# Transformer block with two paged attentions and slotted top-two mixture of experts

A Trainium2 kernel in Tile, and a series of changes to it. Each change is traced through the code, then its result is given.

`Driver` interleaves Python generators: dense ones, such as `proj` and `up`, run in the order they were added, and streams such as `prompt_attn` and `down` resume by an estimated time. Projections use high and low F32R parts on the tensor engine, attention scores pass through PSUM banks, and cache pages arrive by indirect DMA. The 16 experts are handled as 8 pairs with `CAP` = 64 slots per expert; their 48 weight parts pass through four pools of 8, 5, 3 and 2 slots, token rows are gathered from `x2_d` into `xes`, and `combine` adds each pair's result into `x2`. `overflow` computes, under `tc.If(cnt > CAP)`, what did not fit into the slots, and `final_out` scales and stores the rows. The scheduler derives ordering from tile accesses and from hints such as `tc.issue_after`, and gives each tile its slot at its first write.

## The inputs

The reference program's inputs, by name, type and shape:

~~~text
x_prompt: float32 [1, 256, 1024]
x_sample: float32 [8, 4, 1024]
cache_sb_k: float32 [1, 20, 128, 8, 64]
cache_sb_v: float32 [1, 20, 128, 8, 64]
cache_moba_k: float32 [1, 20, 128, 8, 64]
cache_moba_v: float32 [1, 20, 128, 8, 64]
page_table: int32 [8, 2]
g_mix: float32 [1, 1024]
w_in: float32 [1, 1024, 5120]
w_proj_sb: float32 [1, 512, 1024]
w_proj_moba: float32 [1, 512, 1024]
w_out: float32 [1, 1024, 1024]
g_ffn: float32 [1, 1024]
w_router_group: float32 [1, 1024, 4]
b_router_group: float32 [1, 4]
w_router_expert: float32 [1, 1024, 16]
b_router_expert: float32 [1, 16]
w_expert_gate: float32 [1, 16, 1024, 256]
w_expert_up: float32 [1, 16, 1024, 256]
w_expert_down: float32 [1, 16, 256, 1024]
g_final: float32 [1024]
~~~

## The kernel

This version passes the check below. Parts that the changes do not touch are left out, as marked.

~~~python
from collections import deque
import numpy as np
import concourse.bass as bass
import concourse.tile as tile
from concourse import mybir
F32 = mybir.dt.float32
F32R = mybir.dt.float32r
BF16 = mybir.dt.bfloat16
I32 = mybir.dt.int32
AF = mybir.ActivationFunctionType
ALU = mybir.AluOpType
AX = mybir.AxisListType
PSUM = bass.MemoryType.PSUM
DRAM = bass.MemoryType.DRAM
D = 1024
NP_, NS = 256, 32
NT = NP_ + NS
NB, NQ = 8, 4
NH, HD = 8, 64
PAGE = 128
NPHYS = 20
NE, FE = 16, 256
CAP = 64
EPS = 1e-6
NEG = -1e30
BIG = 32768
TW = (128, 128, 32)
def const_blob():
# ... lines 29 to 51 left out
    cols["io64"] = np.tile(1 + np.arange(64)[None, :], (128, 1))
    cols["g4"] = np.tile(np.arange(16)[None, :] // 4, (128, 1))
    cols["io16"] = np.tile(np.arange(16)[None, :], (128, 1))
# ... lines 55 to 61 left out
BLOB, AT = const_blob()
TC_ARGS = {"schedule_with_timeline_sim": True}
RINGS = (8, 5, 3, 2)
class Driver:
    def __init__(self):
        self.now = 0.0
        self.dense = deque()
        self.streams = []
    def spawn(self, gen, delay=0.0):
        self.streams.append([self.now + delay, gen])
    def add(self, gen):
        self.dense.append(gen)
    def step_dense(self):
        while self.dense:
            try:
                self.now += next(self.dense[0])
                return True
            except StopIteration:
                self.dense.popleft()
        return False
    def run(self, drain_dense=True):
        while True:
            for st in self.streams:
                if st[0] <= self.now:
                    try:
                        cost, lat = next(st[1])
                        self.now += cost
                        st[0] = self.now + lat
                    except StopIteration:
                        self.streams.remove(st)
                    break
            else:
                if not self.streams and not drain_dense:
                    return
                if self.step_dense():
                    continue
                if not self.streams:
                    return
                self.now = min(st[0] for st in self.streams)
def build(tc, I, O):
    nc = tc.nc
    V = nc.vector
    mm = nc.tensor.matmul
    cst = tc.alloc_tile_pool(name="cst", bufs=1)
    gt = tc.alloc_tile_pool(name="gt", bufs=2)
    wr = tc.alloc_tile_pool(name="wr", bufs=3)
    wp = tc.alloc_tile_pool(name="wp", bufs=3)
    gx = tc.alloc_tile_pool(name="gx", bufs=1)
    gy = tc.alloc_tile_pool(name="gy", bufs=1)
    at = tc.alloc_tile_pool(name="at", bufs=1)
    ps = tc.alloc_tile_pool(name="ps", bufs=4, space=PSUM)
    dr = tc.alloc_tile_pool(name="dr", bufs=1, space=DRAM)
# ... lines 114 to 116 left out
    x2_d = dr.tile([NT, D + 4], F32, name="x2_d")
    NBUF = {"mm": 2, "at": 4, "ss": 1, "po": 1}
    def P(tag, name):
        return ps.tile([128, 512], F32, tag=tag, name=name, bufs=NBUF[tag])
    drv = Driver()
    xs = [at.tile([128, D], F32, tag="pg", name=f"xs{t}", bufs=5) for t in range(3)]
    blob = cst.tile([128, BLOB.shape[1]], F32, name="blob")
    gmix = cst.tile([128, 8], F32, name="gmix")
    ptb = cst.tile([128, 16], I32, name="ptb")
# ... lines 126 to 128 left out
    g8 = cst.tile([8, 128], F32, name="g8")
# ... lines 130 to 133 left out
    def cc(name):
        a, b = AT[name]
        return blob[:, a:b]
    ident = cc("ident")
    bfc = cst.tile([128, 128 * 3 + 4 * 2], BF16, name="bfc")
# ... lines 139 to 142 left out
    rst1 = cst.tile([128, 128 + NT], F32, name="rst1")
# ... lines 144 to 146 left out
    epst = cst.tile([128, 1], F32, name="epst")
    V.memset(epst, EPS)
    st = cst.tile([128, 3, 4], F32, name="st")
    def rstd_of(ss, out, n):
        nc.scalar.activation(out, ss, AF.Ln, bias=epst[:n], scale=1.0 / D)
        return nc.scalar.activation(out, out, AF.Exp, scale=-0.5)
    xT = [gt.tile([128, 4 * NT], F32, tag="xT", name=f"xT{i}").rearrange("p (k t) -> p k t", k=4) for i in range(2)]
    xTh = gy.tile([128, 8, NT], F32R, tag="th", name="xTh")
    xTl = gy.tile([128, 8, NT], F32R, tag="tl", name="xTl")
    rb = cst.tile([128, NT], F32, name="rb")
    rb8 = cst.tile([128, NT], F32, name="rb8")
    xsrc = [xs[0], xs[1], xs[2][0:32]]
    def warm(n, w):
        pt = P("mm", "warm")
        for _ in range(n):
            mm(pt[:, 0:w], ones[:, 0:128], rst1[:, 0:w], start=True, stop=True)
    raws, ring_after, later = {}, {}, {}
    def startup():
# ... lines 165 to 167 left out
        dg = [at.tile([128, 128], F32, tag="t2", name=f"dg{t}", bufs=5) for t in range(3)]
        junk = at.tile([128, D], F32, tag="pg", name="junk", bufs=5)
        pvs, xgs, xgt = [], [], []
        def place(i):
            kk, t = divmod(i, 3)
            return slice(4 * kk, 4 * kk + 4), slice(t * 128, t * 128 + TW[t]), TW[t]
        def square(t):
            n = TW[t]
            nc.scalar.activation(junk[:n], xsrc[t], AF.Square, accum_out=st[:n, t, 0:1])
            rstd_of(st[:n, t, 0:1], st[:n, t, 1:2], n)
        def diag(t):
            n = TW[t]
            V.tensor_scalar_mul(dg[t][:n, 0:n], ident[:n, 0:n], st[:n, t, 1:2])
        def keep_raw(i):
            ks, cols, n = place(i)
            V.tensor_copy(xT[i // 3][:, :, cols], pvs[i])
        def mul(i):
            ks, cols, n = place(i)
            if i < 3:
                xgt.append(at.tile([128, 1040], F32, tag="KT", name=f"xg{i}", bufs=4)[:, 0:1024].rearrange("p (k t) -> p k t", k=8))
            xgs.append(xgt[i % 3][:, ks, :])
            V.tensor_mul(xgs[i][:, :, 0:n], pvs[i], gmix[:, ks, None].broadcast_to([128, 4, n]))
        def high(i):
            ks, cols, n = place(i)
            nc.scalar.copy(xTh[:, ks, cols], xgs[i][:, :, 0:n])
        def low(i, eng):
            ks, cols, n = place(i)
            eng.tensor_sub(xTl[:, ks, cols], xgs[i][:, :, 0:n], xTh[:, ks, cols].bitcast(F32))
# ... lines 196 to 215 left out
        h = wp.tile([128, 8, 128], F32R, tag="wh", name="hi4")
# ... lines 217 to 222 left out
        l = wp.tile([128, 8, 128], F32R, tag="wl", name="li4")
# ... lines 224 to 237 left out
        pidx = cst.tile([128, NB], I32, name="pidx")
# ... lines 239 to 262 left out
    def raw(key, src, shape=(8, 256)):
        if key not in raws:
            t = wr.tile([128, *shape], F32, tag="raw", name=f"raw{key}")
# ... lines 266 to 275 left out
    def split_h(src, name, shape=(8, 128)):
        h = wp.tile([128, *shape], F32R, tag="wh", name=f"h{name}")
        nc.scalar.copy(h, src)
        return h
    def split_l(src, h, name, shape=(8, 128)):
        l = wp.tile([128, *shape], F32R, tag="wl", name=f"l{name}")
        V.tensor_sub(l, src, h.bitcast(F32))
        return l
    def split(src, name, shape=(8, 128)):
        if name in splits:
            return splits[name]
        h = split_h(src, name, shape)
        return h, split_l(src, h, name, shape)
    def held(h, l, mh, ml, o, ks=None):
        n = len(mh)
        ks = ks or range(n)
        for k in ks:
            mm(o, h[:, k, :], mh[k], start=(k == 0), stop=False)
            mm(o, h[:, k, :], ml[k], start=False, stop=False)
            yield 247.0
        for k in ks:
            mm(o, l[:, k, :], mh[k], start=False, stop=(k == n - 1))
            if k % 2:
                yield 247.0
    def ks_of(t, n):
        return [t[:, k, :] for k in range(n)]
    w_in = I["w_in"].rearrange("(k p) c -> p k c", p=128)
    def g1(ct, fin):
        c = ct // 2
        r = raw(f"i{c}", w_in[:, :, c * 256:(c + 1) * 256])
        with tc.issue_after(first[0].ins), tc.issue_after(first[1].ins):
            h, l = split(r[:, :, (ct % 2) * 128:(ct % 2) * 128 + 128], f"i{ct}")
        pt = P("mm", f"g{ct}")
        yield from held(h, l, ks_of(xTh, 8), ks_of(xTl, 8), pt[:, 0:NT])
        fin(pt[:, 0:NT])
    oT = [gy.tile([128, 4, NT], F32, name=f"oT{x}") for x in range(2)]
    gates = {}
    pad = []
    for i in range(3):
        t = at.tile([128, 384], F32, name=f"pad{i}")
# ... lines 316 to 318 left out
    S = [dict(), dict()]
    for x in range(2):
        S[x]["kT"] = at.tile([128, 4, NT], F32, tag="kT", name=f"kT{x}", bufs=2)
        S[x]["qT"] = at.tile([128, 4, NT], F32, tag="qT", name=f"qT{x}", bufs=2)
        S[x]["vn"] = at.tile([128, 3, 512], F32, tag="vn", name=f"vn{x}", bufs=2)
        S[x]["left"] = 12
    names = [("p_sbk", "p_sbv", "s_sbk", "s_sbv"), ("p_mk", "p_mv", "s_mk", "s_mv")]
    def store(dp, ds, j, nt):
        js = slice(j * 128, (j + 1) * 128)
        nc.sync.dma_start(O[dp].rearrange("(t p) c -> p t c", p=128)[:, :, js], nt[:, 0:2, :])
        nc.sync.dma_start(O[ds][:, js], nt[0:32, 2, :])
    def done(x):
        S[x]["left"] -= 1
        if S[x]["left"] == 0:
            drv.spawn(prompt_attn(x), (0.0, 500.0)[x])
            start_sample(x)
    def start_sample(x):
        if S[x]["left"] or (x == 1 and "through" not in S[0]):
            return
        Qb = at.tile([128, 4, NB, NH, NQ], F32, tag="Qb", name=f"Qb{x}")
        nc.gpsimd.memset(Qb, 0.0)
        for j in range(4):
            for s in range(2):
                nc.gpsimd.tensor_copy(Qb[64 * s:64 * s + 64, j, :, 2 * j + s, :],
                                      S[x]["qT"][64 * s:64 * s + 64, j, 256:NT].rearrange("p (b q) -> p b q", q=NQ))
        S[x]["Qb"] = Qb
        drv.spawn(sample_attn(x), (3904.0, 3300.0)[x])
    def to_nat(src, name):
        pt = P("at", f"nt{name}")
        pv = pt[:, 0:384].rearrange("p (t c) -> p t c", t=3)
        for t in range(3):
            nc.tensor.transpose(pv[:, t, :], src[:, t * 128:(t + 1) * 128], ident)
        return pv
    def k_plain(x, j):
        kT = S[x]["kT"]
        pt = P("at", f"ntk{x}{j}")
        pv = pt[:, 0:384].rearrange("p (t c) -> p t c", t=3)
        for t in range(3):
            nc.tensor.transpose(pv[:TW[t], t, :], kT[:, j, t * 128:t * 128 + TW[t]], ident)
        nt = at.tile([128, 3, 128], F32, tag="nat", name=f"nk{x}{j}", bufs=4)
        nc.any.tensor_copy(nt[:, 0:2, :], pv[:, 0:2, :])
        nc.any.tensor_copy(nt[0:32, 2, :], pv[0:32, 2, :])
        store(names[x][0], names[x][2], j, nt)
        done(x)
        yield 270.0, 0.0
    def v_plain(x, j, src):
        pv = to_nat(src, f"v{x}{j}")
        vn = S[x]["vn"][:, :, j * 128:(j + 1) * 128]
        nc.any.tensor_copy(vn, pv)
        store(names[x][1], names[x][3], j, vn)
        done(x)
        yield 330.0, 0.0
# ... lines 371 to 373 left out
    def roped(x, j, src, isq):
        pv = to_nat(src, f"r{isq}{j}")
        nt = at.tile([128, 3, 128], F32, tag="nat", name=f"nr{isq}{j}", bufs=4)
        nc.any.tensor_copy(nt, pv)
        v = nt.rearrange("p t (h d) -> p t h d", d=HD)
        a = at.tile([128, 3, 2, 16], F32, tag="ra", name=f"ra{isq}{j}", bufs=2)
        b = at.tile([128, 3, 2, 16], F32, tag="rb", name=f"rb{isq}{j}", bufs=2)
        G = nc.vector
# ... lines 382 to 384 left out
        G.tensor_add(v[:, :, :, 0:16], a, b)
        if not isq:
            store(names[x][0], names[x][2], j, nt)
        yield 330.0, 5271.0
        pt = P("at", f"rt{isq}{j}")
        for t in range(3):
            n = TW[t]
            nc.tensor.transpose(pt[:, t * 128:t * 128 + n], nt[:n, t, :], ident[:n, :n])
        if isq:
            V.tensor_scalar_mul(S[x]["qT"][:, j, :], pt[:, 0:NT], 0.125)
        else:
            nc.any.tensor_copy(S[x]["kT"][:, j, :], pt[:, 0:NT])
        done(x)
        yield 270.0, 0.0
    def next_pad():
        npad[0] += 1
        return pad[npad[0] % 3]
    def fin_k0(j):
        def fin(o):
            i = V.tensor_mul(S[0]["kT"][:, j, :], o, rb)
            if j == 0:
                first.append(i)
            with tc.issue_after(i.ins):
                for n in later[j]:
                    later["f"](n)
            drv.spawn(k_plain(0, j), 1620.0)
        return fin
    def fin_q0(j):
        def fin(o):
            V.tensor_mul(S[0]["qT"][:, j, :], o, rb8)
            done(0)
        return fin
    def fin_v(x, j):
        def fin(o):
            t = next_pad()
            V.tensor_mul(t[:, 0:NT], o, rb)
            drv.spawn(v_plain(x, j, t), 926.0)
        return fin
    def fin_r(x, j, isq):
        def fin(o):
            t = next_pad()
            V.tensor_mul(t[:, 0:NT], o, rb)
            drv.spawn(roped(x, j, t, isq), 712.0)
        return fin
    def fin_g(i):
        def fin(o):
            g = gx.tile([128, NT], F32, tag="g", name=f"gate{i}", bufs=18)
            V.tensor_mul(g, o, rb)
            gates[i] = g
        return fin
    def soft_sb(sc, w, resets, name):
        t = at.tile([128, 384], F32, tag="t1", name=f"t1{name}", bufs=2)
        nc.scalar.activation(t[:, :w], sc, AF.Abs)
        nc.scalar.activation(t[:, :w], t[:, :w], AF.Exp, scale=-1.0)
        nc.scalar.activation(t[:, :w], t[:, :w], AF.Ln, bias=1.0)
        s = at.tile([128, 384], F32, tag="t2", name=f"t2{name}", bufs=5)
        V.scalar_tensor_tensor(s[:, :w], sc, 0.0, t[:, :w], op0=ALU.max, op1=ALU.add)
        V.tensor_tensor_scan(out=t[:, :w][:, ::-1], data0=resets[:, ::-1], data1=s[:, :w][:, ::-1],
                             initial=0.0, op0=ALU.mult, op1=ALU.add)
        V.tensor_sub(s[:, :w], sc, t[:, :w])
        nc.scalar.activation(s[:, :w], s[:, :w], AF.Exp)
        return s
    last_exp = {}
    def soft_mx(sc, segs, name):
        s = at.tile([128, 384], F32, tag="t2", name=f"p{name}", bufs=5)
        m = at.tile([128, 4], F32, tag="m", name=f"m{name}", bufs=4)
        for i, (a, b) in enumerate(segs):
            V.tensor_reduce(m[:, i:i + 1], sc[:, a:b], axis=AX.X, op=ALU.max, negate=True)
            last_exp[name[0] == "s"] = nc.scalar.activation(s[:, a:b], sc[:, a:b], AF.Exp, bias=m[:, i:i + 1],
                                                            accum_out=m[:, 2 + i:3 + i])
        ns = len(segs)
        V.reciprocal(m[:, 2:2 + ns], m[:, 2:2 + ns])
        for i, (a, b) in enumerate(segs):
            V.tensor_scalar_mul(s[:, a:b], s[:, a:b], m[:, 2 + i:3 + i])
        return s
    def prompt_attn(x):
        msk = strictb if x == 0 else inclb
        kT, qT, vn = S[x]["kT"], S[x]["qT"], S[x]["vn"]
        wgt, t0 = {}, {}
        lat = 20529.0 if x == 0 else 8702.0
        def score(h):
            j, lo = h // 2, 64 * (h % 2)
            q, k = qT[lo:lo + 64, j, :], kT[lo:lo + 64, j, :]
            pt = P("at", f"sc{x}{h}")
            mm(pt[:, 0:128], q[:, 0:128], k[:, 0:128], start=True, stop=False)
            mm(pt[:, 0:128], identb, msk, start=False, stop=True)
            mm(pt[:, 128:384], q[:, 128:256], k[:, 0:256], start=True, stop=False)
            mm(pt[:, 256:384], identb, msk, start=False, stop=True)
            if x == 0:
                wgt[h] = soft_sb(pt[:, 0:384], 384, rst, f"{x}{h}")
            else:
                wgt[h] = soft_mx(pt, [(0, 128), (128, 384)], f"{x}{h}")
        for i in range(5):
            if i < 4:
                score(2 * i)
                yield 800.0, (1266.0, 3412.0)[x]
                score(2 * i + 1)
                t0[i] = drv.now + 800
                yield 800.0, 0.0
            if i == 0:
                continue
            j = i - 1
            wait = max(0.0, t0[j] + lat - drv.now)
            if wait:
                yield 0.0, wait
            aT = []
            for h in (2 * j, 2 * j + 1):
                pa = P("at", f"pa{x}{h}")
                for c in range(3):
                    nc.tensor.transpose(pa[:, c * 128:(c + 1) * 128], wgt[h][:, c * 128:(c + 1) * 128], ident)
                aT.append(wgt[h])
                nc.any.tensor_copy(aT[-1], pa[:, 0:384])
                yield 330.0, 0.0
            yield 0.0, (1080.0, 928.0)[x]
            po = P("po", f"po{x}{j}")
            for c in range(2):
                for s in range(2):
                    h = 2 * j + s
                    mm(po[64 * s:64 * s + 64, 128 * c:256], vn[:, c, h * 64:(h + 1) * 64],
                       aT[s][:, 256 * c:256 + 128 * c], start=(c == 0), stop=(c == 1))
            nc.any.tensor_copy(oT[x][:, j, 0:256], po[:, 0:256])
            yield 640.0, (1110.0, 200.0)[x]
    def pages(src, b, name):
        t = at.tile([128, 1024], F32, tag="pg", name=name, bufs=5)
        nc.gpsimd.indirect_dma_start(out=t, out_offset=None, in_=src,
                                     in_offset=bass.IndirectOffsetOnAxis(ap=pidx[:, b:b + 1], axis=0),
                                     bounds_check=NPHYS * PAGE // 2 - 1, oob_is_err=False)
        return t.rearrange("p (c d) -> p c d", c=2)
    def sample_attn(x):
        ck, cv = (I["cache_sb_k"], I["cache_sb_v"]) if x == 0 else (I["cache_moba_k"], I["cache_moba_v"])
        kT, vn, Qb = S[x]["kT"], S[x]["vn"], S[x]["Qb"]
        for G in range(2):
            pt = P("ss", f"ss{x}{G}")
            KT = []
            for bb in range(4):
                b = 4 * G + bb
                kp = pages(ck, b, f"kp{x}{b}")
                kt = at.tile([128, 1040], F32, tag="KT", name=f"KT{x}{b}", bufs=4).rearrange("p (j t) -> p j t", j=4)
# ... lines 523 to 546 left out
            own = at.tile([128, 8, 4], F32, tag="own", name=f"own{x}{G}", bufs=2)
# ... lines 548 to 560 left out
            om = at.tile([128, 512], F32, tag="om", name=f"om{x}{G}")
# ... lines 562 to 590 left out
    gz = tc.alloc_tile_pool(name="gz", bufs=1)
    xm = tc.alloc_tile_pool(name="xm", bufs=1, side="right")
    x2 = xm.tile([128, 3, D + 4], F32, name="x2")
# ... lines 594 to 597 left out
    oTh = [gz.tile([128, 4, NT], F32R, name="oTh0"), gy.tile([128, 4, NT], F32R, tag="th", name="oTh1")]
    oTl = [gz.tile([128, 4, NT], F32R, name="oTl0"), gy.tile([128, 4, NT], F32R, tag="tl", name="oTl1")]
    def split_o(x):
        nc.scalar.copy(oTh[x], oT[x])
        V.tensor_sub(oTl[x], oT[x], oTh[x].bitcast(F32))
# ... lines 603 to 605 left out
    def proj(x, c4):
        r = raw(f"p{x}{c4 // 2}", wpr[x][:, :, c4 // 2 * 512:c4 // 2 * 512 + 512], (4, 512))
        h, l = split(r[:, :, c4 % 2 * 256:c4 % 2 * 256 + 256], f"p{x}{c4}", (4, 256))
        for i in range(2):
# ... lines 610 to 621 left out
            mh[ct] = gx.tile([128, NT], F32R, tag="g", name=f"mh{ct}", bufs=18)
            nc.scalar.copy(mh[ct], gates[ct])
            ml[ct] = gx.tile([128, NT], F32R, tag="g", name=f"ml{ct}", bufs=18)
            last_ml[ct] = V.tensor_sub(ml[ct], gates[ct], mh[ct].bitcast(F32))
    wro = xm.tile([128, 8, 24], F32, name="wro")
# ... lines 627 to 629 left out
    gffn = xm.tile([128, 8], F32, name="gffn")
    nc.sync.dma_start(gffn, I["g_ffn"].rearrange("(k p) -> p k", p=128))
    V.tensor_mul(wro, wro, gffn[:, :, None].broadcast_to([128, 8, 24]))
    br = xm.tile([128, 24], F32, name="br")
# ... lines 634 to 636 left out
    gpk = xm.tile([128, 8], F32, name="gpk")
# ... lines 638 to 640 left out
    trib = xm.tile([128, 128], BF16, name="trib")
    nc.gpsimd.tensor_copy(trib, cc("tri"))
    onesb = xm.tile([128, 128], BF16, name="onesb")
    nc.gpsimd.memset(onesb, 1.0)
    tokf = cc("tok").rearrange("p (t c) -> p t c", c=2)
    tokb = xm.tile([128, 3, 2], BF16, name="tokb")
    nc.gpsimd.tensor_copy(tokb, tokf)
    def out_weights(dt):
        c = dt // 2
        r = raw(f"o{c}", w_out[:, :, c * 256:(c + 1) * 256])
        return split(r[:, :, (dt % 2) * 128:(dt % 2) * 128 + 128], f"o{dt}")
# ... lines 652 to 665 left out
    def outp(dt):
        h, l = out_weights(dt)
        o = P("at" if dt % 2 else "mm", f"o{dt}")[:, 0:NT]
        yield from held(h, l, mh, ml, o)
        residual(dt, o)
    def residual(dt, o):
        xt = xT[dt // 4][:, dt % 4, :]
        V.tensor_add(xt, o, xt)
        sx = rb8 if dt else rb
        sq = nc.scalar.activation(sx, xt, AF.Square)
        if dt == 1:
            with tc.issue_after(sq.ins):
                nc.scalar.preload_act_table_set("natural_log_exp_and_others")
        if 0 < dt < 7:
            nc.gpsimd.tensor_add(rb, rb, sx)
        drv.spawn(back(dt, xt, sx), 900.0)
    def rows_out(cs):
        nc.sync.dma_start(x2_d[0:NP_, cs].rearrange("(t p) c -> p t c", p=128), x2[:, 0:2, cs])
        return nc.sync.dma_start(x2_d[NP_:NT, cs], x2[0:32, 2, cs])
    def sum_squares(sx, last):
        for t in range(3):
            n = TW[t]
            mm(lgp[:n, 72 + t:73 + t], sx[:, t * 128:t * 128 + n], ones[:, 0:1], start=False, stop=last,
               skip_group_check=True)
    def natural(t, c, copy=nc.scalar.copy):
        n = TW[t]
        pb = P("at", f"bk{t}{c}")
        for k in range(4):
            nc.tensor.transpose(pb[:n, k * 128:(k + 1) * 128], xT[c][:, k, t * 128:t * 128 + n], ident)
        copy(x2[:n, t, c * 512:(c + 1) * 512], pb[:n])
    def back(dt, xt, sx):
        if dt == 7:
            natural(0, 0, V.tensor_copy)
            sum_squares(rb, False)
        for t in range(3):
            n = TW[t]
            mm(lgp[:n, t * 24:(t + 1) * 24], xt[:, t * 128:t * 128 + n], wro[:, dt, :], start=(dt == 0 and t == 0),
               stop=(dt == 7), skip_group_check=True)
        if dt == 7:
            sum_squares(sx, True)
        yield 400.0, 0.0
    rings = [tc.alloc_tile_pool(name="ring0", bufs=RINGS[0], side="right")]
    W = {}
    parts = [(pr, kind, i) for pr in range(8) for kind in (0, 1, 2) for i in range(2)]
    def ring_part(n):
        pr, kind, i = parts[n]
        slot, r = n % sum(RINGS), 0
        while slot >= RINGS[r]:
            slot -= RINGS[r]
            r += 1
        e = 2 * pr + i
        t = rings[r].tile([128, 2048], F32, tag="raw" if r == 2 else "w", name=f"w{pr}{kind}{i}")
        if kind == 2:
            W[pr, kind, i] = t.rearrange("p (k d) -> p k d", k=2)
            return [(W[pr, kind, i], I["w_expert_down"][e].rearrange("(p k) d -> p k d", k=2))]
        w = W[pr, kind, i] = t.rearrange("p (k f) -> p k f", k=4)
        ks = slice(4 * kind, 4 * kind + 4)
        return [(w[:, :, 0:256], I["w_expert_gate"][e].rearrange("(p k) f -> p k f", k=8)[:, ks, :]),
                (w[:, :, 256:512], I["w_expert_up"][e].rearrange("(p k) f -> p k f", k=8)[:, ks, :])]
    nload = [0]
    def ring_loads(n, eng=nc.sync):
        for _ in range(n):
            for dst, src in ring_part(nload[0]):
                eng.dma_start(dst, src)
            nload[0] += 1
    ring_after.update({"p00": 2, "p01": 1, "p10": 1, "p11": 1, "o0": 0, "o1": 2, "o2": 3, "o3": 3})
    for x in range(2):
        for c4 in range(4):
            drv.add(proj(x, c4))
    drv.run()
    gz.release()
    gy.release()
    rings += [tc.alloc_tile_pool(name="ring1", bufs=RINGS[1], side="right"), wr]
    drv.add(outp01())
    for dt in range(2, 8):
        drv.add(outp(dt))
    drv.run()
    ring_loads(RINGS[2])
    gx.release()
    wp.release()
    wk = tc.alloc_tile_pool(name="wk", bufs=1)
    rings.append(tc.alloc_tile_pool(name="ring3", bufs=RINGS[3], side="right"))
    mo = tc.alloc_tile_pool(name="mo", bufs=1)
    def s3(name, *dims, dt=F32):
        return mo.tile([128, 3, *dims], dt, name=name)
    def bc(ap, *dims):
        return ap.broadcast_to([128, 3, *dims])
# ... lines 753 to 755 left out
    xes = [wk.tile([128, D + 4], F32, name=f"xe{i}") for i in range(3)]
    for i in range(3):
        nc.gpsimd.memset(xes[(i + 1) % 3], 0.0)
    ioi = mo.tile([128, 384], I32, tag="PT", name="ioi")
    nc.gpsimd.iota(ioi, pattern=[[1, 384]], base=0, channel_multiplier=0)
    io384 = wk.tile([128, 384], F32, name="io384")
# ... lines 762 to 791 left out
    OH = [s3("OH0", 16), s3("OH1", 16)]
# ... lines 793 to 807 left out
    oh0 = mo.tile([128, 3, 2, CAP], F32, tag="PT", name="oh0")
    onehot = [mo.tile([128, 16, CAP], BF16, tag="y" + "hhl"[t], name=f"oneh{t}", bufs=2) for t in range(3)]
    inv = wk.tile([128, 8], I32, name="inv")
    invf = wk.tile([128, 8], F32, name="invf")
    i1 = mo.tile([128, 8], F32, name="i1")
# ... lines 813 to 816 left out
    def mark(t, e0, e1):
        V.tensor_tensor(onehot[t][:, e0:e1, :], posm[:, t, e0:e1, None].broadcast_to([128, e1 - e0, CAP]),
                        cc("io64")[:, None, :].broadcast_to([128, e1 - e0, CAP]), op=ALU.is_equal)
    def slots_of(t, pr):
        if pr == 0:
            return oh0[:TW[t], t].rearrange("p e s -> p (e s)")
        return onehot[t][:TW[t], 2 * pr:2 * pr + 2, :].rearrange("p e s -> p (e s)")
    def index_mm(p0, p1):
        for pr in range(p0, p1):
            for t in range(3):
                mm(piv[:, pr, :], slots_of(t, pr), (tokb if pr else tokf)[:TW[t], t, :], start=(t == 0), stop=(t == 2))
    def index(p0, p1):
        rs = slice(p0, p1)
        V.tensor_scalar(i1[:, rs], piv[:, rs, 1], float(BIG), None, op0=ALU.add)
        V.tensor_add(inv[:, rs], piv[:, rs, 0], i1[:, rs])
        V.tensor_add(invf[:, rs], piv[:, rs, 0], i1[:, rs])
    def fetch(pr):
        return nc.gpsimd.indirect_dma_start(out=xes[1 + pr % 2], out_offset=None, in_=x2_d[:, :],
                                            in_offset=bass.IndirectOffsetOnAxis(ap=inv[:, pr:pr + 1], axis=0),
                                            bounds_check=NT - 1, oob_is_err=False)
    xe0 = {}
    def pick_mm(kk):
        xe0[kk] = P("at", f"xe0{kk}")
        for t in range(3):
            n = TW[t]
            for k in range(4):
                mm(xe0[kk][:, k * 128:(k + 1) * 128], x2[:n, t, 4 * kk + k:D:8], slots_of(t, 0), start=(t == 0 and k == 0), stop=(t == 2),
                   skip_group_check=True)
    def pick(kk):
        ks = slice(4 * kk, 4 * kk + 4)
        V.tensor_mul(xeTs[0][:, ks, :], xe0[kk].rearrange("p (k t) -> p k t", k=4), gpk[:, ks, None].broadcast_to([128, 4, 128]))
# ... lines 848 to 854 left out
    mxc = mo.tile([128, 1], F32, name="mxc")
    mxi = mo.tile([128, 1], I32, name="mxi")
    wsl = wk.tile([128, 8], F32, name="wsl")
# ... lines 858 to 877 left out
    xeTs[0] = gt.tile([128, 4 * NT], F32, tag="xT", name="xeT0")[:, 0:D].rearrange("p (k t) -> p k t", k=8)
    rsl[0] = mo.tile([128, 1], F32, tag="rsl", name="rsl0", bufs=3)
# ... lines 880 to 884 left out
    V.tensor_tensor(w2, ee, bc(es[:, :, None], 2), op=ALU.mult)
    V.tensor_tensor(cw, OH[0], bc(w2[:, :, 0:1], 16), op=ALU.mult)
    V.tensor_tensor(tmp, OH[1], bc(w2[:, :, 1:2], 16), op=ALU.mult)
    V.tensor_add(cw, cw, tmp)
    pick(1)
    for t in range(3):
        mark(t, 6, 16)
    V.tensor_copy(cw3[:, :, :, 0], cw)
    V.tensor_sub(tmp, cw, cw3[:, :, :, 0])
    V.tensor_copy(cw3[:, :, :, 1], tmp)
    V.tensor_sub(cw3[:, :, :, 2], tmp, cw3[:, :, :, 1])
    def late_router():
        for t in range(3):
            mm(cums[:, 48:64], onesb[:TW[t], :], OHs[:TW[t], t, :], start=(t == 0), stop=(t == 2))
        index_mm(3, 8)
        index(3, 8)
        V.tensor_reduce(mxc, cums[:, 48:64], axis=AX.X, op=ALU.max)
        V.tensor_copy(mxi, mxc)
        V.tensor_scalar(tmp, posm, float(CAP) + 0.5, None, op0=ALU.is_ge)
        V.tensor_mul(cw, cw, tmp)
        hold.__exit__(None, None, None)
    def slot_weights():
        cw0 = mo.tile([128, 3, 2, 3], F32, name="cw0")
        nc.gpsimd.tensor_copy(cw0, cw3[:, :, 0:2, :])
        for pr in range(8):
            for t in range(3):
                n = TW[t]
                cw_t = cw0[:n, t] if pr == 0 else cw3[:n, t, 2 * pr:2 * pr + 2, :]
                mm(pwv[:, pr, :], slots_of(t, pr), cw_t.rearrange("p e c -> p (e c)"), start=(t == 0), stop=(t == 2))
        for i in range(2):
            V.tensor_reduce(wsl[64 * i:64 * i + 64, :], pwv[64 * i:64 * i + 64, :, 3 * i:3 * i + 3], axis=AX.X, op=ALU.add)
    def overflow():
        cw_d = dr.tile([128, 3, NE], F32, name="cw_d")
        nc.scalar.dma_start(cw_d, cw)
        cnt = nc.values_load(mxi[0:1, 0:1], min_val=0, max_val=NT)
        xnT = [mo.tile([128, 4, 128], F32, tag="yl", name=f"oxn{i}", bufs=2) for i in range(2)]
        wt = xes[0][:, 0:512].rearrange("p (k f) -> p k f", k=4)
        wdt = xes[0][:, 512:1024]
        hh = mo.tile([128, 256], F32, tag="h", name="ohh")
        hT = mo.tile([128, 256], F32, tag="hT", name="ohT")
        cwe = mo.tile([128, 2], F32, name="cwe")
        with tc.If(cnt > CAP):
            for t in range(3):
                n = TW[t]
                r = x2[:n, t, D:D + 1]
                for k in range(8):
                    pt = P("at", f"ox{t}{k}")
                    nc.tensor.transpose(pt[:, 0:n], x2[:n, t, k:D:8], ident[:n, :n])
                    V.tensor_scalar_mul(xnT[k // 4][:, k % 4, 0:n], pt[:, 0:n], gpk[:, k:k + 1])
                with tc.For_i(0, NE, 1) as e:
                    nc.scalar.dma_start(cwe[:, 0:1], cw_d[:, t, bass.ds(e, 1)])
                    V.tensor_mul(cwe[:n, 1:2], cwe[:n, 0:1], r)
                    for fk in range(2):
                        fs = slice(fk * 128, (fk + 1) * 128)
                        for wn in ("w_expert_gate", "w_expert_up"):
                            src = I[wn][bass.ds(e, 1)].rearrange("o (p k) f -> p (o k) f", k=8)
                            pg = P("at", f"op{wn}{t}{fk}")
                            for k in range(8):
                                if k % 4 == 0:
                                    nc.scalar.dma_start(wt, src[:, k:k + 4, fs])
                                mm(pg[:n, 0:128], xnT[k // 4][:, k % 4, 0:n], wt[:, k % 4, :], start=(k == 0), stop=(k == 7))
                            if wn == "w_expert_gate":
                                nc.scalar.activation(hh[:n, 0:128], pg[:n, 0:128], AF.Silu, scale=r)
                            else:
                                V.scalar_tensor_tensor(hh[:n, 0:128], hh[:n, 0:128], cwe[:n, 1:2], pg[:n, 0:128],
                                                       op0=ALU.mult, op1=ALU.mult)
                        ph = P("at", f"oph{t}{fk}")
                        nc.tensor.transpose(ph[:, 0:n], hh[:n, 0:128], ident[:n, :n])
                        V.tensor_copy(hT[:, 0:n], ph[:, 0:n])
                        for c in range(2):
                            cs = slice(c * 512, (c + 1) * 512)
                            nc.scalar.dma_start(wdt, I["w_expert_down"][bass.ds(e, 1)].rearrange("o f d -> (o f) d")[fs, cs])
                            pd = P("at", f"opd{t}{fk}{c}")
                            mm(pd[:n], hT[:, 0:n], wdt, start=True, stop=True)
                            V.tensor_add(x2[:n, t, cs], x2[:n, t, cs], pd[:n])
    gfb = xes[0][:, 0:D]
    fz = xes[1][:, 0:D]
    def turn(pr):
        xeT = gt.tile([128, 4 * NT], F32, tag="xT", name=f"xeT{pr}")[:, 0:D].rearrange("p (k t) -> p k t", k=8)
        xv = xes[1 + pr % 2][:, 0:D].rearrange("t (p k) -> t k p", k=8)
        rsl[pr] = mo.tile([128, 1], F32, tag="rsl", name=f"rsl{pr}", bufs=3)
        for kk in range(2):
            pt = P("at", f"xe{pr}{kk}")
            pv = pt.rearrange("p (k t) -> p k t", k=4)
            for k in range(4):
                nc.tensor.transpose(pv[:, k, :], xv[:, 4 * kk + k, :], ident)
            ks = slice(4 * kk, 4 * kk + 4)
            i = V.tensor_mul(xeT[:, ks, :], pv, gpk[:, ks, None].broadcast_to([128, 4, 128]))
        with tc.issue_after(i.ins):
            V.tensor_copy(rsl[pr], xes[1 + pr % 2][:, D:D + 1])
        xeTs[pr] = xeT
    def up(pr):
        pt = P("mm", f"gu{pr}")
        if pr == 6:
            nc.sync.dma_start(gfb, I["g_final"][None, :].broadcast_to([128, D]))
        for k in range(8):
            for i in range(2):
                mm(pt[64 * i:64 * i + 64, :], xeTs[pr][:, k, 64 * i:64 * i + 64], W[pr, k // 4, i][:, k % 4, :],
                   start=(k == 0), stop=(k == 7))
            if pr == 0 and k == 4:
                late_router()
            if k == (3 if pr else 6) and pr < 7:
                turn(pr + 1)
                if pr + 3 < 8:
                    fetch(pr + 3)
            if pr == 0 and k == 7:
                slot_weights()
            yield 920.0
        if pr == 0:
            overflow()
            ring_loads(48 - sum(RINGS))
        h = mo.tile([128, 256], F32, tag="h", name=f"h{pr}")
        nc.scalar.activation(h, pt[:, 0:256], AF.Silu, scale=rsl[pr])
        if pr == 7:
            tc.keep_in_program_order(nc.scalar.preload_act_table_set("natural_log_exp_and_others"))
        V.scalar_tensor_tensor(h, pt[:, 256:512], rsl[pr], h, op0=ALU.mult, op1=ALU.mult)
        drv.spawn(down(pr, h), 1922.0)
    kept = []
    def down(pr, h):
# ... lines 1004 to 1008 left out
        for k in range(2):
            nc.tensor.transpose(ph[:, k * 128:(k + 1) * 128], hv[:, k, :], ident)
        hT = mo.tile([128, 2, 128], F32, tag="hT", name=f"hT{pr}")
        nc.any.tensor_copy(hT, ph[:, 0:256].rearrange("p (k t) -> p k t", k=2))
        if pr == 7:
            next(kept[0])
        PT = mo.tile([128, 384], F32R, tag="PT", name=f"PT{pr}")
# ... lines 1016 to 1018 left out
        if pr < 7:
            y = mo.tile([128, D], F32, tag="y", name=f"y{pr}")
        for c in range(2):
# ... lines 1022 to 1026 left out
            if pr == 7 and c == 1:
                y1 = mo.tile([128, 512], F32, tag="yh", name="y71", bufs=2)
# ... lines 1029 to 1032 left out
            yh = mo.tile([128, 512], F32R, tag="yh", name=f"yh{pr}{c}", bufs=2)
            high = nc.scalar.activation(yh, pd, AF.Copy, scale=wsl[:, pr:pr + 1])
            yl = mo.tile([128, 512], F32R, tag="yl", name=f"yl{pr}{c}", bufs=2)
# ... lines 1036 to 1056 left out
    def combine(pr, PT, ys):
        for c in range(2):
            for t in (1, 0, 2):
                if pr < 7 and t == 2:
                    continue
                n = TW[t]
                pq = P("at", f"pq{pr}{t}{c}")
                sel = PT[:, t * 128:(t + 1) * 128]
                for n_, y in enumerate(ys[c]):
                    mm(pq, sel if len(ys[c]) > 1 else sel.bitcast(F32), y, start=(n_ == 0), stop=(y is ys[c][-1]))
                cs = slice(c * 512, (c + 1) * 512)
                V.tensor_add(x2[:n, t, cs], x2[:n, t, cs], pq[:n])
                if pr == 7:
                    final_square(t, c)
                yield 430.0, (675.0 if t != 1 else 0.0)
        if pr < 7:
            pq = P("at", f"pq{pr}2")
            for g in range(4):
                mm(pq[32 * g:32 * g + 32, 0:256], PT[:, 256:288].bitcast(F32), ys[2][:, 256 * g:256 * g + 256], start=True, stop=True)
            for g in range(4):
                cs = slice(g * 256, (g + 1) * 256)
                V.tensor_add(x2[:32, 2, cs], x2[:32, 2, cs], pq[32 * g:32 * g + 32, 0:256])
            yield 430.0, 300.0
    def final_square(t, c):
        n = TW[t]
        junk = gt.tile([128, 4 * NT], F32, tag="xT", name=f"fj{t}{c}")[:, 0:512]
        nc.scalar.activation(junk[:n], x2[:n, t, c * 512:(c + 1) * 512], AF.Square, accum_out=st[:n, t, c:c + 1])
        if t == 1:
            nc.gpsimd.tensor_tensor(fz[:, c * 512:(c + 1) * 512], x2[:, t, c * 512:(c + 1) * 512], gfb[:, c * 512:(c + 1) * 512], op=ALU.mult)
        if c:
            V.tensor_scalar(st[:n, t, 2:3], st[:n, t, 0:1], 1.0 / D, EPS, op0=ALU.mult, op1=ALU.add)
            nc.scalar.activation(st[:n, t, 3:4], st[:n, t, 1:2], AF.Ln, bias=st[:n, t, 2:3], scale=1.0 / D)
            nc.scalar.activation(st[:n, t, 3:4], st[:n, t, 3:4], AF.Exp, scale=-0.5)
    def final_out(t):
        n = TW[t]
        y = x2[:n, t, 0:D]
        out = O["y_prompt"][t * 128:(t + 1) * 128, :] if t < 2 else O["y_sample"]
        for u in range(2 if t < 2 else 1):
            us = slice(u * 512, (u + 1) * 512) if t < 2 else slice(0, D)
            if t == 1:
                V.tensor_scalar_mul(fz[:, us], fz[:, us], st[:n, t, 3:4])
                nc.sync.dma_start(out[:, us], fz[:, us])
                continue
            V.scalar_tensor_tensor(y[:, us], y[:, us], st[:n, t, 3:4], gfb[:n, us], op0=ALU.mult, op1=ALU.mult)
            nc.sync.dma_start(out[:, us], y[:, us])
    for pr in range(8):
        drv.add(up(pr))
    drv.run()
    order.__exit__(None, None, None)
    mo.release()
    wk.release()
    for r in (3, 1, 0, 2):
        rings[r].release()
    gt.release()
    xm.release()
    dr.release()
    ps.release()
    cst.release()
_IN_SHAPES = {
# ... lines 1116 to 1119 left out
    "w_out": (D, D), "g_ffn": (D,), "w_router_group": (D, 4), "b_router_group": (4,), "w_router_expert": (D, 16),
    "b_router_expert": (16,), "w_expert_gate": (NE, D, FE), "w_expert_up": (NE, D, FE), "w_expert_down": (NE, FE, D),
    "g_final": (D,),
}
_OUT_SHAPES = [
# ... lines 1125 to 1130 left out
def kernel(**inputs):
    import concourse.bacc as _bacc
    from concourse.bass_utils import run_bass_kernel_spmd as _run
    nc = _bacc.Bacc("TRN2", target_bir_lowering=False, num_devices=1)
    arrays, I, O = {}, {}, {}
    for name, shape in _IN_SHAPES.items():
        arrays[f"in_{name}"] = np.ascontiguousarray(np.asarray(inputs[name]).reshape(shape))
    arrays["in_blob"] = BLOB
    for name, a in arrays.items():
        I[name[3:]] = nc.dram_tensor(name, a.shape, mybir.dt.from_np(a.dtype), kind="ExternalInput").ap()
    for name, shape, _ in _OUT_SHAPES:
        O[name] = nc.dram_tensor(f"out_{name}", shape, F32, kind="ExternalOutput").ap()
# ... lines 1143 to 1147 left out
~~~

## The check

Each version is built for the chip and then run in the instruction-level simulator with its race detector on. The run must end, and the outputs must be finite and agree with the reference within bounds. A version can fail by a data race (a PSUM bank conflict among them), a semaphore race, a deadlock, NaN or inf, wrong values, a read of memory that it has not written, or a refusal by the build. The simulator fills memory that was never written with NaN and refuses most reads of bytes that still belong to an earlier tile. Tile gives a tile its slot at its first write; tiles of one tag take their slots in the order in which the code first writes them, while other ready work may be reordered; a deadlock over slots is found when the kernel is built.

## Change 1, to the kernel above

~~~diff
--- before.py
+++ after.py
@@ -707,14 +707,16 @@
     rings = [tc.alloc_tile_pool(name="ring0", bufs=RINGS[0], side="right")]
     W = {}
     parts = [(pr, kind, i) for pr in range(8) for kind in (0, 1, 2) for i in range(2)]
-    def ring_part(n):
-        pr, kind, i = parts[n]
+    def ring_slot(n, name):
         slot, r = n % sum(RINGS), 0
         while slot >= RINGS[r]:
             slot -= RINGS[r]
             r += 1
+        return rings[r].tile([128, 2048], F32, tag="raw" if r == 2 else "w", name=name)
+    def ring_part(n):
+        pr, kind, i = parts[n]
         e = 2 * pr + i
-        t = rings[r].tile([128, 2048], F32, tag="raw" if r == 2 else "w", name=f"w{pr}{kind}{i}")
+        t = ring_slot(n, f"w{pr}{kind}{i}")
         if kind == 2:
             W[pr, kind, i] = t.rearrange("p (k d) -> p k d", k=2)
             return [(W[pr, kind, i], I["w_expert_down"][e].rearrange("(p k) d -> p k d", k=2))]
@@ -913,13 +915,12 @@
                 mm(pwv[:, pr, :], slots_of(t, pr), cw_t.rearrange("p e c -> p (e c)"), start=(t == 0), stop=(t == 2))
         for i in range(2):
             V.tensor_reduce(wsl[64 * i:64 * i + 64, :], pwv[64 * i:64 * i + 64, :, 3 * i:3 * i + 3], axis=AX.X, op=ALU.add)
+    cw_d = dr.tile([128, 3, NE], F32, name="cw_d")
     def overflow():
-        cw_d = dr.tile([128, 3, NE], F32, name="cw_d")
-        nc.scalar.dma_start(cw_d, cw)
         cnt = nc.values_load(mxi[0:1, 0:1], min_val=0, max_val=NT)
         xnT = [mo.tile([128, 4, 128], F32, tag="yl", name=f"oxn{i}", bufs=2) for i in range(2)]
-        wt = xes[0][:, 0:512].rearrange("p (k f) -> p k f", k=4)
-        wdt = xes[0][:, 512:1024]
+        wt = xes[2][:, 0:512].rearrange("p (k f) -> p k f", k=4)
+        wdt = xes[2][:, 512:1024]
         hh = mo.tile([128, 256], F32, tag="h", name="ohh")
         hT = mo.tile([128, 256], F32, tag="hT", name="ohT")
         cwe = mo.tile([128, 2], F32, name="cwe")
@@ -927,9 +928,10 @@
             for t in range(3):
                 n = TW[t]
                 r = x2[:n, t, D:D + 1]
+                nc.scalar.dma_start(xes[1][:n], x2_d[t * 128:t * 128 + n, :])
                 for k in range(8):
                     pt = P("at", f"ox{t}{k}")
-                    nc.tensor.transpose(pt[:, 0:n], x2[:n, t, k:D:8], ident[:n, :n])
+                    nc.tensor.transpose(pt[:, 0:n], xes[1][:n, k:D:8], ident[:n, :n])
                     V.tensor_scalar_mul(xnT[k // 4][:, k % 4, 0:n], pt[:, 0:n], gpk[:, k:k + 1])
                 with tc.For_i(0, NE, 1) as e:
                     nc.scalar.dma_start(cwe[:, 0:1], cw_d[:, t, bass.ds(e, 1)])
@@ -957,6 +959,9 @@
                             pd = P("at", f"opd{t}{fk}{c}")
                             mm(pd[:n], hT[:, 0:n], wdt, start=True, stop=True)
                             V.tensor_add(x2[:n, t, cs], x2[:n, t, cs], pd[:n])
+                for c in range(2):
+                    final_square(t, c)
+                final_out(t)
     gfb = xes[0][:, 0:D]
     fz = xes[1][:, 0:D]
     def turn(pr):
@@ -991,7 +996,7 @@
                 slot_weights()
             yield 920.0
         if pr == 0:
-            overflow()
+            nc.scalar.dma_start(cw_d, cw)
             ring_loads(48 - sum(RINGS))
         h = mo.tile([128, 256], F32, tag="h", name=f"h{pr}")
         nc.scalar.activation(h, pt[:, 0:256], AF.Silu, scale=rsl[pr])
@@ -1087,9 +1092,12 @@
             V.tensor_scalar(st[:n, t, 2:3], st[:n, t, 0:1], 1.0 / D, EPS, op0=ALU.mult, op1=ALU.add)
             nc.scalar.activation(st[:n, t, 3:4], st[:n, t, 1:2], AF.Ln, bias=st[:n, t, 2:3], scale=1.0 / D)
             nc.scalar.activation(st[:n, t, 3:4], st[:n, t, 3:4], AF.Exp, scale=-0.5)
+    outs = []
     def final_out(t):
         n = TW[t]
-        y = x2[:n, t, 0:D]
+        if not outs:
+            outs.append(ring_slot(48, "outs"))
+        y = outs[0][:n, t // 2 * D:t // 2 * D + D]
         out = O["y_prompt"][t * 128:(t + 1) * 128, :] if t < 2 else O["y_sample"]
         for u in range(2 if t < 2 else 1):
             us = slice(u * 512, (u + 1) * 512) if t < 2 else slice(0, D)
@@ -1097,11 +1105,12 @@
                 V.tensor_scalar_mul(fz[:, us], fz[:, us], st[:n, t, 3:4])
                 nc.sync.dma_start(out[:, us], fz[:, us])
                 continue
-            V.scalar_tensor_tensor(y[:, us], y[:, us], st[:n, t, 3:4], gfb[:n, us], op0=ALU.mult, op1=ALU.mult)
+            V.scalar_tensor_tensor(y[:, us], x2[:n, t, us], st[:n, t, 3:4], gfb[:n, us], op0=ALU.mult, op1=ALU.mult)
             nc.sync.dma_start(out[:, us], y[:, us])
     for pr in range(8):
         drv.add(up(pr))
     drv.run()
+    overflow()
     order.__exit__(None, None, None)
     mo.release()
     wk.release()
~~~

The change runs `overflow` after `drv.run()`, reloading rows from `x2_d`, using `xes[2]` for weights, repeating `final_square` and `final_out` there, and staging outputs in a `ring_slot(48, "outs")` tile. Two things are to be checked: whether the slot given to `outs` is free of expert weights at its first write, and whether `gfb`, `cw_d` and unscaled sums in `x2` are intact when `overflow` reads them.

`ring_slot(48, "outs")` computes 48 % 18 = 12; less the 8 of ring 0 that is ring 1, tag "w", five slots. Parts 8 to 12, 26 to 30 and 44 to 47 come before it there, so `outs` is the fifteenth tile. Parts 44 to 47 take four of the slots of `w410`, `w411`, `w420`, `w421` and `w500`, which leaves the fifth for `outs`. Pairs 4 and 5 are the only readers of those five, and none of their work waits for `outs`. Its 2048 columns hold tile 0 in the first 1024 and tile 2 in the rest.

`gfb` lies in `xes[0]` and is loaded in `up(6)`. `wt` and `wdt` now lie in `xes[2]`, last read by `turn(7)`. `cw_d` is filled in `up(0)`, after `late_router` masked `cw`, and nothing rewrites it. `final_out` writes `y` or `fz`, so `x2` keeps its unscaled sums, and the expert input comes from `x2_d` through `xes[1]`. After `drv.run()` both "xT" slots fall free for the repeated `final_square`.

Verdict: it passes the check.

Result: the version passed the check.

## Change 2, to the kernel above

~~~diff
--- before.py
+++ after.py
@@ -353,11 +353,11 @@
         kT = S[x]["kT"]
         pt = P("at", f"ntk{x}{j}")
         pv = pt[:, 0:384].rearrange("p (t c) -> p t c", t=3)
-        for t in range(3):
-            nc.tensor.transpose(pv[:TW[t], t, :], kT[:, j, t * 128:t * 128 + TW[t]], ident)
+        for t, a in enumerate((0, 128, NT - 128)):
+            nc.tensor.transpose(pv[:, t, :], kT[:, j, a:a + 128], ident)
         nt = at.tile([128, 3, 128], F32, tag="nat", name=f"nk{x}{j}", bufs=4)
         nc.any.tensor_copy(nt[:, 0:2, :], pv[:, 0:2, :])
-        nc.any.tensor_copy(nt[0:32, 2, :], pv[0:32, 2, :])
+        nc.any.tensor_copy(nt[0:32, 2, :], pv[96:128, 2, :])
         store(names[x][0], names[x][2], j, nt)
         done(x)
         yield 270.0, 0.0
@@ -388,8 +388,7 @@
         yield 330.0, 5271.0
         pt = P("at", f"rt{isq}{j}")
         for t in range(3):
-            n = TW[t]
-            nc.tensor.transpose(pt[:, t * 128:t * 128 + n], nt[:n, t, :], ident[:n, :n])
+            nc.tensor.transpose(pt[:, t * 128:(t + 1) * 128], nt[:, t, :], ident)
         if isq:
             V.tensor_scalar_mul(S[x]["qT"][:, j, :], pt[:, 0:NT], 0.125)
         else:
@@ -462,25 +461,27 @@
         kT, qT, vn = S[x]["kT"], S[x]["qT"], S[x]["vn"]
         wgt, t0 = {}, {}
         lat = 20529.0 if x == 0 else 8702.0
-        def score(h):
-            j, lo = h // 2, 64 * (h % 2)
-            q, k = qT[lo:lo + 64, j, :], kT[lo:lo + 64, j, :]
-            pt = P("at", f"sc{x}{h}")
-            mm(pt[:, 0:128], q[:, 0:128], k[:, 0:128], start=True, stop=False)
-            mm(pt[:, 0:128], identb, msk, start=False, stop=True)
-            mm(pt[:, 128:384], q[:, 128:256], k[:, 0:256], start=True, stop=False)
-            mm(pt[:, 256:384], identb, msk, start=False, stop=True)
-            if x == 0:
-                wgt[h] = soft_sb(pt[:, 0:384], 384, rst, f"{x}{h}")
-            else:
-                wgt[h] = soft_mx(pt, [(0, 128), (128, 384)], f"{x}{h}")
+        def scores(j):
+            pts = [P("at", f"sc{x}{2 * j + s}") for s in range(2)]
+            qk = [(qT[64 * s:64 * s + 64, j, :], kT[64 * s:64 * s + 64, j, :]) for s in range(2)]
+            for a, b, w in ((0, 128, 128), (128, 384, 256)):
+                for s in range(2):
+                    q, k = qk[s]
+                    mm(pts[s][:, a:b], q[:, a:a + 128], k[:, 0:w], start=(a == 0), stop=False, skip_group_check=True)
+            for s in range(2):
+                for a in (0, 256):
+                    mm(pts[s][:, a:a + 128], identb, msk, start=False, stop=(a == 256), skip_group_check=True)
+            for s in range(2):
+                h = 2 * j + s
+                if x == 0:
+                    wgt[h] = soft_sb(pts[s][:, 0:384], 384, rst, f"{x}{h}")
+                else:
+                    wgt[h] = soft_mx(pts[s], [(0, 128), (128, 384)], f"{x}{h}")
         for i in range(5):
             if i < 4:
-                score(2 * i)
-                yield 800.0, (1266.0, 3412.0)[x]
-                score(2 * i + 1)
-                t0[i] = drv.now + 800
-                yield 800.0, 0.0
+                scores(i)
+                t0[i] = drv.now + 1100
+                yield 1100.0, 0.0
             if i == 0:
                 continue
             j = i - 1
~~~

The change makes the third-tile transposes in `k_plain` and `roped` full width and replaces `score` with `scores`, which interleaves two heads' matmuls with one `start=True` per PSUM tile. Two things are to be checked: whether every row of `nt[:, 2, :]` that `roped` transposes is written and finite, and whether the first matmul into columns 128 to 384 of each `pts` tile overwrites.

`nc.any.tensor_copy(nt, pv)` writes all 128 rows of each block of `nt`. Rows 32 to 127 of block 2 come from pad columns 288 to 383. `nc.gpsimd.memset(t[:, NT:384], 0.0)` fills these in each pad tile, so they hold written data, and the kernel above already reads them in `to_nat`, which transposes three blocks of 128 columns; `G.tensor_add` in `roped` likewise already runs over all 128 rows. The full transpose moves them to columns 288 to 383 of `pt`, and `pt[:, 0:NT]` takes 288 columns. In `k_plain` the third block starts at 288 - 128 = 160, inside `kT`; tokens 256 to 287 land on rows 96 to 127, which the copy takes.

Each `pts` tile is one bank of 512 fp32 values. Its first matmul, `a` = 0, has `start=True` over 128 partitions. The Trainium skill, "PSUM — Partial Sum Buffer", states that this clears the written bits of the whole bank in those quadrants, and that matmuls complete in program order. Columns 128 to 383 therefore have clear bits, and the `a` = 128 matmul overwrites. Both masks then find set bits and add. The other head uses another bank, so a pair takes two of four "at" slots.

Verdict: it passes the check.

Result: the version passed the check.

## Change 3, on top of change 1

~~~diff
--- before.py
+++ after.py
@@ -996,7 +996,7 @@
                 slot_weights()
             yield 920.0
         if pr == 0:
-            nc.scalar.dma_start(cw_d, cw)
+            overflow()
             ring_loads(48 - sum(RINGS))
         h = mo.tile([128, 256], F32, tag="h", name=f"h{pr}")
         nc.scalar.activation(h, pt[:, 0:256], AF.Silu, scale=rsl[pr])
~~~

The change replaces the copy of `cw` into `cw_d` in `up(0)` with a call of `overflow`, keeping the later call after `drv.run()`. Two things are to be checked: whether the `outs` tile can get its ring slot at its first write in program order, and whether `cw_d` is written before `overflow` reads it.

In `up(0)` the block's `final_out` is the first to call `ring_slot(48, "outs")`: 48 % 18 = 12, which is ring 1 with five slots. Parts 8 to 12, `w110`, `w111`, `w120`, `w121` and `w200`, hold all five, and their readers, pairs 1 and 2, follow the block in the code. `outs` has no free slot there.

`cw_d` has lost its only writer, `nc.scalar.dma_start(cw_d, cw)`, so `cw_d[:, t, bass.ds(e, 1)]` reads unwritten DRAM. That needs a run that enters the branch, and the build comes first.

In the body `final_square` precedes `final_out`, so tag "xT" of `gt` is met before `outs`. The six `fj{t}{c}` tiles use both of its slots, and the block, one scheduling unit, needs both free. `turn(1)` at `k == 6` has put `xeT1` into one. The 16 matmuls of `up(1)` release it; in the code's order they come after the block, the last eight behind `turn(2)`, which reads the `xes[1]` that the block writes. The block waits for `up(1)`, and `up(1)` stands behind the block.

Verdict: it deadlocks.

Result: the version deadlocked.

~~~text
DeadlockException: Deadlock detected!
Tile w501_4066 (needed by I-4067, InstDMACopy from kernel.py::731) is waiting for a slot of tag 'raw' of pool 'wr' (bufs=3); all of that tag's slots are held by w201_3340, w210_3343, w211_3346.
Tile w520_4075 (needed by I-4076, InstDMACopy from kernel.py::731) is waiting for a slot of tag 'w' of pool 'ring3' (bufs=2); all of that tag's slots are held by w220_3411, w221_3415.
Tile PT1_4217 (needed by I-4218, InstTensorScalarPtr from kernel.py::1021) is waiting for a slot of tag 'PT' of pool 'mo' (bufs=1); all of that tag's slots are held by PT0_4126.
Tile w320_4043 (needed by I-4044, InstDMACopy from kernel.py::731) is waiting for a slot of tag 'w' of pool 'ring0' (bufs=8); all of that tag's slots are held by w020_2929, w021_3088, w100_3090, w101_3168, w300_4031, w301_4034, w310_4037, w311_4040.
[cut]
~~~

## Change 4, on top of change 1

~~~diff
--- before.py
+++ after.py
@@ -1105,7 +1105,7 @@
                 V.tensor_scalar_mul(fz[:, us], fz[:, us], st[:n, t, 3:4])
                 nc.sync.dma_start(out[:, us], fz[:, us])
                 continue
-            V.scalar_tensor_tensor(y[:, us], x2[:n, t, us], st[:n, t, 3:4], gfb[:n, us], op0=ALU.mult, op1=ALU.mult)
+            V.scalar_tensor_tensor(y[:, us], y[:, us], st[:n, t, 3:4], gfb[:n, us], op0=ALU.mult, op1=ALU.mult)
             nc.sync.dma_start(out[:, us], y[:, us])
     for pr in range(8):
         drv.add(up(pr))
~~~

The change makes `final_out` take the first operand of its `scalar_tensor_tensor` from `y`, the view of `outs[0]`, where it took `x2`. Two things are to be checked: whether `y` holds the summed rows of tile `t` when that instruction reads it, and whether the repeated `final_out` in `overflow` starts from unscaled, updated sums.

`y` is `outs[0][:n, t // 2 * D:t // 2 * D + D]`, and the only instruction that writes `outs` is this `scalar_tensor_tensor`. The sums are elsewhere: `combine` runs `V.tensor_add(x2[:n, t, cs], x2[:n, t, cs], pq[:n])`, and no line copies `x2` into `outs`. `ring_slot(48, "outs")` gives 48 % 18 = 12, which is ring 1 with five slots. Parts 8 to 12, 26 to 30 and 44 to 47 precede it, so `outs` is the fifteenth tile. Parts 44 to 47 reuse four of the slots of `w410`, `w411`, `w420`, `w421` and `w500`, and `outs` gets the fifth. Its first write is also its first read, so the operand is fetched while the bytes are still those of an expert weight. The simulator refuses such a read; a chip would scale the weights and store them as output.

The repeat in `overflow` has a second fault: it would read rows that the first call had already scaled, without the `pd` sums added to `x2`. A repeat follows a first call, so the read of the earlier tile's bytes is met first.

Verdict: it reads memory that it has not written, or goes out of bounds.

Result: the version read memory that it had not written, or went out of bounds.

~~~text
RuntimeError: Attempt to read data for sbuf tensor outs_4418 (id: 519) accessed memory that's potentially conflicting with
  - w421_3681 (line 715, 
~~~
